# A change to a kernel

A Trainium2 kernel in raw Bass. Each change is traced through the code before it is run; then its result is given, and at the end why.

## The inputs

From the reference program:

~~~python
D_MODEL = 1024
BATCH = 1
SEQ = 256
DEPTH = 1
SSD_INNER = 2 * D_MODEL
SSD_HEAD_DIM = 64
SSD_HEADS = SSD_INNER // SSD_HEAD_DIM
SSD_GROUPS = 8
SSD_HEADS_PER_GROUP = SSD_HEADS // SSD_GROUPS
SSD_STATE = 128
SSD_CONV = 4
SSD_CHUNK = 128
SSD_CONV_DIM = SSD_INNER + 2 * SSD_GROUPS * SSD_STATE
SC_WIDTH = D_MODEL
SC_KERNEL = 3
N_EXPERTS = 64
TOP_K = 8
N_EXPERT_GROUPS = 8
TOPK_EXPERT_GROUPS = 4
D_EXPERT = 256
ROUTED_SCALE = 2.5
MOE_BLOCK = 128
LN_EPS = 1e-5
RMS_EPS = 1e-5
ALPHA = (2.0 * DEPTH) ** 0.25
BETA = (8.0 * DEPTH) ** -0.25
_IN_SIZES = (SSD_INNER, SSD_CONV_DIM, SSD_HEADS, SC_WIDTH, SC_WIDTH, SC_WIDTH, D_MODEL, D_MODEL)
IN_COLS = int(sum(_IN_SIZES))
IN_SPLITS = [int(v) for v in np.cumsum(_IN_SIZES)[:-1]]
DEPTH_2 = 2
HEAD_DIM = 64
FOX_HEADS = 8
FOX_WIDTH = FOX_HEADS * HEAD_DIM
POOL_GROUPS = 4
POOL_WINDOWS = (2, 4, 8, 16)
POOL_WIDTH = D_MODEL - FOX_WIDTH
POOL_GROUP_DIM = POOL_WIDTH // POOL_GROUPS
Q_BLOCK = 128
DECAY_LORA = 64
def setup_inputs(seed=0):
    out = dict(first_inputs(seed))
    for name, value in second_inputs(seed + 1).items():
        if name != "x":
            out[name + "_2"] = value
    return out
def setup_inputs(seed=0):
    import zlib
    import numpy as np
    out = dict(_drawn_inputs(seed))
    spreads = {}
    factors = {'ssd_conv_b': 8.0,
     'ssd_D': 7.569,
     'ssd_norm_w': 2.861,
     'hy_q_gain_2': 4.024,
     'hy_k_gain_2': 4.089,
     'rw_k_k_2': 6.462,
     'rw_ln_b_2': 6.932}
    for name, (base, spread) in spreads.items():
        noise = np.random.default_rng([zlib.crc32(name.encode()), seed]).standard_normal(out[name].shape)
        drawn = base * np.exp(spread * noise) if base else spread * noise
        out[name] = __import__('jax').numpy.asarray(drawn.astype(out[name].dtype))
    for name, factor in factors.items():
        out[name] = (out[name] * factor).astype(out[name].dtype)
    return out
~~~

## The kernel

This version passes the check below. Parts that the changes do not touch are left out, as marked.

~~~python
from contextlib import ExitStack
import numpy as np
import concourse.bass as bass
from concourse import mybir
from concourse.alu_op_type import AluOpType as ALU
ACT = mybir.ActivationFunctionType
F32 = mybir.dt.float32
F32R = mybir.dt.float32r
BF16 = mybir.dt.bfloat16
I32 = mybir.dt.int32
AX = mybir.AxisListType.X
P = 128
T = 256
D = 1024
# ... lines 15 to 22 left out
AREA = HI_KB + 8 * HIS
# ... lines 24 to 31 left out
        self.flag, self.limit, self.after, self.items, self.adds = flag, limit, after, [], 0
class Queue:
    def __init__(self, name, core):
        self.main = Count(name, core.sem("s_" + name))
        self.side = Count(name + "_if", core.sem("s_" + name + "_if"))
# ... lines 37 to 40 left out
    def do(self, after, emit):
        count = self.side if self.open else self.main
# ... lines 43 to 54 left out
    def branch(self, flag, limit, after=()):
# ... lines 56 to 62 left out
    def emit(self, eng, items, seen):
# ... lines 64 to 68 left out
        for item in items:
            if isinstance(item, Branch):
                with eng.If_cmp(self.regs[item.flag], item.limit, "IS_GT"):
                    self.emit(eng, item.items, dict(seen))
                with eng.Else():
                    for count, value in item.after:
                        eng.wait_ge(count.sem, value)
                    eng.sem_inc(self.side.sem, item.adds)
# ... lines 77 to 86 left out
    def act(self, after, out, in_, func=ACT.Copy, **kw):
        return self.do(after, lambda e: e.activation(out, in_, func, **kw))
    def tt(self, after, out, a, b, op):
        return self.do(after, lambda e: e.tensor_tensor(out, a, b, op=op))
    def ts(self, after, out, a, s1, op0, s2=None, op1=ALU.bypass, **kw):
# ... lines 92 to 128 left out
class Core:
    def __init__(self, nc, ctx, ins):
# ... lines 131 to 139 left out
        self.banks = [Bank(ctx.enter_context(nc.psum_tensor(f"ps{i}", [P, 512], F32))) for i in range(8)]
# ... lines 141 to 145 left out
    def buf(self, name, kb, shape, dt=F32):
        n = 1
        for s in shape[1:]:
            n *= s
        assert kb * 1024 + n * (2 if dt == BF16 else 4) <= 212800, (name, kb)
        return self.nc.alloc_sbuf_tensor_at(name, list(shape), dt, offset=self.base + int(kb * 1024))
    def load(self, out, in_, after=(), queue=None):
# ... lines 153 to 184 left out
class Stream:
    def __init__(self, core, plan, wts, experts):
# ... lines 187 to 189 left out
        self.lead, self.late = HIS, 0
        self.slots = [Slot(i, *p) for i, p in enumerate(plan)]
        self.next = self.nready = self.issued = 0
        at = [RING_KB + 8 * i for i in range(RING)] + [AREA + k for k in MORE] + [HI_KB + 8 * i for i in range(HIS)]
        self.raw = [core.buf(f"wraw{i}", kb, [P, SLOT]) for i, kb in enumerate(at)]
        self.lo = [core.buf(f"wlo{i}", kb, [P, SLOT], F32R) for i, kb in enumerate(at[:RING])]
        self.hi = [core.buf(f"whi{i}", HI_KB + 8 * i, [P, SLOT], F32R) for i in range(HIS)]
        self.before = [()] * len(at)
# ... lines 198 to 243 left out
        _, place, part, group = s.key
# ... lines 245 to 266 left out
        s.ready = [a, b]
    def take(self, key):
# ... lines 269 to 272 left out
        self.look(s, self.lead - self.late)
# ... lines 274 to 295 left out
KINDS = dict(f=iter(FIXED_PAIRS), s=iter(SOLOS), p=iter(PAIRS), q=iter(QUADS))
# ... lines 297 to 330 left out
def plan():
    out = []
    def add(key, tiles, split=True):
        out.append((key, tiles, split))
    def pair(key, mat, m0, nk=8, split=True):
        add(key, [(mat, P * k, m0 + P * m) for k in range(nk) for m in range(2)], split)
    def rows(key, *r0):
        add(key, [("ada", r, P * q) for r in r0 for q in range(8)], False)
    for j in range(8):
        rows(("ada", j), 1024 + P * j, P * j)
        add(("sc_ch", j), [("w_in", P * j, m0 + P * m) for m0 in (7200, 8224) for m in range(8)])
    add("dt", [("w_dt", P * k, 0) for k in range(8)])
    for i in range(4):
        pair(("B", i), "w_in", 4096 + 256 * i)
    for i in range(4):
        pair(("C", i), "w_in", 5120 + 256 * i)
    for i in range(8):
        pair(("xs", i), "w_in", 2048 + 256 * i)
# ... lines 349 to 364 stand in the diff
            rows(("ada", 20 + i // 2), *spare[12 + i // 2])
    for i in range(4):
        pair(("w_o", i), "w_o", 256 * i)
    add("router", [("w_router", P * k, 0) for k in range(4)], False)
    pair("sh_gate", "sh_gate", 0)
    pair("sh_up", "sh_up", 0)
    add("sh_down", [("sh_down", P * k, P * m) for m in range(8) for k in range(2)])
    for group in GROUPS:
        for half in range(2):
            for p in group:
                add(("expert", p, half, group), range(16), False)
        for p in group:
            add(("expert", p, 2, group), range(16), False)
    def across(key, mat, m0, split=True):
        for half in range(2):
            add((key, half), [(mat, P * k, m0 + P * m) for k in range(4 * half, 4 * half + 4) for m in range(4)], split)
# ... lines 381 to 396 left out
    for i, k0 in enumerate((4, 6, 0, 2)):
# ... lines 398 to 413 left out
def constants():
    c = {}
    c["ident"] = np.eye(P)
    c["mean"] = np.full((P, P), 1.0 / D)
# ... lines 418 to 450 left out
def layer(S, keys, x, evac, banks, nk=8, steps=2, half=None):
    K = S.core
    hi, lo, ready = x
    mts = {}
    mine = {}
    for key in keys:
        tiles = list(enumerate(S.find(key).tiles))
        n = len(tiles) // 2
        mine[key] = tiles if half is None else tiles[n * half:n * (half + 1)]
        for _, (mat, _, m0) in mine[key]:
            mts.setdefault((mat, m0), len(mts))
    for key in keys:
        s = S.find(key) if half else S.take(key)
        nt = len(mine[key])
        for n, (t, (mat, k0, m0)) in enumerate(mine[key]):
            mt, k = mts[mat, m0], k0 // P
            pairno, odd = divmod(mt, 2)
            first, last = k == 0 and odd == 0, k == nk - 1
            if first:
                bank = banks[K.turn % len(banks)]
                K.turn += 1
            after = [s.ready if n == 0 else [], bank.free if first else [], ready[k]]
            o = bank[:, T * odd:T * (odd + 1)]
            w = slice(TILE * t, TILE * (t + 1))
            if s.split:
                tok = K.pe.mm(after, (o, s.hi[:, w], hi[:, k, :], first, False), (o, s.hi[:, w], lo[:, k, :], False, False),
                              (o, s.lo[:, w], hi[:, k, :], False, last))
            else:
                tok = K.pe.mm(after, (o, s.raw[:, w], hi[:, k, :], first, last))
            if n == nt - 1:
                s.done.append(tok)
            if last and (odd == 1 or mt == len(mts) - 1):
                bank.free = evac(pairno, bank, tok)
            if S.late and n == nt // 4:
                S.look(s, S.lead)
            if (n + 1) % max(1, nt // steps) == 0:
                yield
def weave(main, side, per, jobs=()):
    jobs = iter(jobs)
    for _ in main:
        for _ in range(per):
            next(side, None)
        for job in jobs:
# ... lines 494 to 499 stand in the diff
def drain(*gens):
    for gen in gens:
        for _ in gen:
            pass
def halves(ap):
    return ap.rearrange("p (i t) -> p i t", i=2)
def split_x(K, xh, xl, k, x32, after, eng=None):
    a = K.act.act(after, xh[:, k, :], x32)
    b = (eng or K.dve).tt([a], xl[:, k, :], x32, xh[:, k, :].bitcast(F32), ALU.subtract)
    return [a, b]
class InverseRoot:
    def __init__(self, K, bank, eps):
        self.K, self.bank, self.eps = K, bank, eps
        self.cols = K.buf(f"root{K.nroot}", 8 + K.nroot / 32, [P, 2])[:, :]
        K.nroot += 1
# ... lines 515 to 524 left out
        K, b = self.K, self.bank
# ... lines 526 to 529 left out
        K, b = self.K, self.bank
        t = K.pe.mm([t, b.free], *[(b[:, P * i:P * (i + 1)], self.cols[:, i:i + 1].to_broadcast([P, P]), K.c["ident"][:, :], i == 0, True) for i in range(2)])
        return b[:, 0:T], t
def layer_norm(K, src, ready, sq, bm, bv, sq_free, out, dst=None, mean=None, gain=None):
# ... lines 534 to 548 left out
    if gain:
        _, gmean, bg, tile, spare = gain
        a = K.dve.ts([t, gmean[1]], spare, bm[:, 0:T], gmean[0], ALU.mult)
        a = K.dve.stt([a, tg], tile, bg[:, 0:T], 1.0 / D, spare, ALU.mult, ALU.subtract)
# ... lines 553 to 555 left out
    r, t = root.row(root.columns())
    late = []
    for j in range(8):
        late.append((j, K.dve.tt([t], dst[:, j, :], dst[:, j, :], r, ALU.mult)))
        if j == 3 and gain:
            tg = K.dve.tt([a, t], tile, tile, r, ALU.mult)
        if j > 1:
            out(*late[j - 2])
    bv.free = [late[7][1]]
    out(*late[6])
    out(*late[7])
    return tg if gain else t
def modulation(K, S, i, share=False):
    s = S.take(("ada", i))
    sums, late = [], []
    for h in range(2):
        j = s.tiles[8 * h][1] // P
        w, a = s.raw[:, D * h:D * (h + 1)], K.acc[:, j:j + 1]
        if share and h:
            t = K.pool.tt([s.ready, K.t_csil, K.prod_free], K.prod[:, :], w, K.csil[:, :], ALU.mult)
            late.append((j, a, t))
        else:
            t = K.dve.do([s.ready, K.t_csil, K.ada_last],
                         lambda e, w=w, a=a: e.tensor_tensor_reduce(K.scr[:, :], w, K.csil[:, :], 1.0, 0.0, ALU.mult, ALU.add, a))
            K.ada_last = [t]
            sums.append((j, t))
        s.done.append(t)
        yield
    for j, a, t in late:
        t = K.act.act([t], K.prod[:, :], K.prod[:, :], accum_out=a)
        K.prod_free = [t]
        sums.append((j, t))
    yield
    for j, t in sums:
        plus = 1.0 if j // 8 in (1, 4) else 0.0
        K.mod_ready[j] = K.dve.stt([t, K.t_par], K.mod[:, j:j + 1], K.acc[:, j:j + 1], plus, K.par[:, C_BADA + j:C_BADA + j + 1], ALU.add, ALU.add)
def first_block(K, S):
    pe, act, dve, pool = K.pe, K.act, K.dve, K.pool
    B = K.banks
    A = AREA
    h_hi = K.buf("h_hi", A, [P, 8, T], F32R)
    h_lo = K.buf("h_lo", A + 8, [P, 8, T], F32R)
    xs = K.buf("xs", A + 16, [P, 16, T])
    Bm = K.buf("Bm", A + 32, [P, 8, T])
    Cm = K.buf("Cm", A + 40, [P, 8, T])
    s_hi = K.buf("s_hi", A + 48, [P, 8, T], F32R)
    s_lo = K.buf("s_lo", A + 56, [P, 8, T], F32R)
    K.csil = csil = K.buf("csil", A + 64, [P, D])
    xT = K.buf("xT", A + 68, [P, 2, 2, T])
    CBm = K.buf("CBm", A + 72, [P, 2, 384])
    E = K.buf("E", A + 75, [P, 2, 2, 384])
    sc = K.buf("sc", A + 81, [P, 2, 2, 384])
    mask = K.buf("mask", A + 87, [P, 384])
    dtT = K.buf("dtT", A + 88.5, [P, 2, 32])
    AcsT = K.buf("AcsT", A + 88.75, [P, 2, 32])
    dt = K.buf("dt", A + 89, [32, T])
    dA = K.buf("dA", A + 90, [32, T])
    Acs = K.buf("Acs", A + 91, [32, T])
    tmp = K.buf("tmp", A + 92, [P, 4, T])
    K.scr = K.buf("scr", A + 115, [P, D], BF16)
    yb = ch = K.buf("yb", A + 100, [P, 8, T])
    gate = K.buf("gate", A + 108, [P, 2, 2, T])
    xf = K.buf("xf", A + 16, [P, 8, T])
    sq = K.buf("sq", A + 24, [P, 8, T])
    K.prod = K.buf("prod", A + 96, [P, D])
    K.prod_free = []
    t_x = K.load(xf[:, :, :], K.ins["xT"].rearrange("p (j t) -> p j t", t=T))
    setup(K)
    par, t_par, ident = K.par, K.t_par, K.c["ident"]
    K.t_csil = K.load(csil[:, :], K.ins["c"].to_broadcast([P, D]))
    S.issue(1)
    t_mask = K.load(mask[:, :], K.cst("mask"), queue=act)
    K.t_csil = act.act([K.t_csil], csil[:, :], csil[:, :], ACT.Silu)
    t = dve.tt([t_x], sq[:, 0:4, :], xf[:, 0:4, :], xf[:, 4:8, :], ALU.add)
    t = dve.tt([t], sq[:, 4:6, :], sq[:, 0:2, :], sq[:, 2:4, :], ALU.add)
    t = t_sum = pe.mm([t, K.t_cst], *[(B[0][:, 0:T], K.c["mean"][:, :], sq[:, 4 + i, :], i == 0, i == 1) for i in range(2)])
    made = [dve.tt([t], xf[:, j, :], xf[:, j, :], B[0][:, 0:T], ALU.subtract) for j in range(8)]
    mods = [modulation(K, S, j, True) for j in range(8)]
    S.lead = 1
    root = InverseRoot(K, B[7], 0)
    root.squares(xf, made, sq, [t_sum])
    next(mods[0])
    next(mods[0])
    t = root.columns()
    next(mods[0])
    r, t = root.row(t)
    rs = K.buf("rs", A + 92, [P, T])
    drain(mods[0])
    t_r = B[7].free = [dve.copy([t], rs[:, :], r)]
    h_ready = []
    for j in range(8):
        x = xf[:, j, :]
        t = dve.tt([t_r], x, x, rs[:, :], ALU.mult)
        t = dve.ts([t, K.mod_ready[8 + j], K.mod_ready[j]], x, x, K.mod[:, 8 + j:9 + j], ALU.mult, K.mod[:, j:j + 1], ALU.add)
# ... lines 650 to 652 left out
        if j < 7:
            drain(mods[j + 1])
        else:
            S.lead, S.late = HIS, 1
            S.ahead(S.find(("B", 0)).index + 1)
        tiles = [(B[m // 2][:, T * (m % 2):T * (m % 2 + 1)], slice(TILE * m, TILE * (m + 1))) for m in range(16)]
        for m, (o, w) in enumerate(tiles):
# ... lines 660 to 665 left out
    for i in range(4):
        B[i].free = [act.act([done[2 * i + 1], K.prod_free], ch[:, 2 * i:2 * i + 2, :], halves(B[i][:, :]))]
# ... lines 668 to 675 left out
        t = act.act([done, t_par], dt[:, :], bank[0:32, 0:T], ACT.Identity, bias=par[0:32, C_DTB:C_DTB + 1])
        dt_raw.append(t)
        return [t]
    def steps_dt():
        d = dt[:, :]
        u, p, z, z2 = (tmp[0:32, i, :] for i in range(4))
        t = dve.stt([dt_raw], u, d, -1.0, d, ALU.mult, ALU.min)
        t = act.act([t], u, u, ACT.Exp)
        ta = act.act([t_par], K.small[0:32, 0:1], par[0:32, C_ALOG:C_ALOG + 1], ACT.Exp)
        yield
        t = dve.ts([t], z, u, 2.0, ALU.add)
        t = dve.recip([t], z, z)
        t = dve.tt([t], z, z, u, ALU.mult)
        t = dve.tt([t], z2, z, z, ALU.mult)
        yield
# ... lines 691 to 703 stand in the diff
        tt = pe.tr([t3, K.t_cst, b.free], ident,
                   *[(b[:, 32 * i:32 * (i + 1)], d[:, P * i:P * (i + 1)]) for i in range(2)],
                   *[(b[:, 64 + 32 * i:96 + 32 * i], Acs[:, P * i:P * (i + 1)]) for i in range(2)])
        t4 = dve.copy([tt], dtT[:, :, :], b[:, 0:64].rearrange("p (i h) -> p i h", i=2))
        t5 = dve.copy([tt], AcsT[:, :, :], b[:, 64:128].rearrange("p (i h) -> p i h", i=2))
        b.free = [t4, t5]
        t_dt.append([t3, t4, t5])
        yield
    dense = [B[0], B[1], B[2]]
    drain(layer(S, ["dt"], h, evac_dt, dense, steps=1))
    late = []
    def silu_late():
        for made, o, t in late:
            made.append(act.act([t], o, o, ACT.Silu))
        late.clear()
    def conv(dst, tile0, made):
        def evac(pairno, bank, done):
            t, js = [], (2 * pairno, 2 * pairno + 1)
            src = [bank[:, T * i:T * (i + 1)] for i in range(2)]
            for i, j in enumerate(js):
                f = tile0 + j
                t.append(act.act([done, t_par], dst[:, j, :], src[i], ACT.Identity, bias=par[:, C_CONVB + f:C_CONVB + f + 1],
                                 scale=par[:, C_CONVW + 96 + f:C_CONVW + 97 + f]))
            silu_late()
            for n in range(1, 4):
                for i, j in enumerate(js):
                    k = C_CONVW + 32 * (3 - n) + tile0 + j
                    o = dst[:, j, n:T]
                    t[i] = dve.stt([t] if n == 1 else [t[i]], o, src[i][:, 0:T - n], par[:, k:k + 1], o, ALU.mult, ALU.add)
            late.extend((made, dst[:, j, :], t[i]) for i, j in enumerate(js))
            return t
        return evac
    B_made, C_made, xs_made = [], [], []
    side = weave(layer(S, [("B", i) for i in range(4)], h, conv(Bm, 16, B_made), dense, steps=1), steps_dt(), 1)
    weave(layer(S, [("C", i) for i in range(4)], h, conv(Cm, 24, C_made), dense, steps=1), side, 1)
    drain(side)
    drain(layer(S, [("xs", i) for i in range(8)], h, conv(xs, 0, xs_made), dense))
# ... lines 741 to 747 stand in the diff
            q = g % 2
            tt = pe.tr([bT.free, xs_made[2 * g], xs_made[2 * g + 1], K.t_cst], ident,
                       *[(bT[:, T * i + P * f:T * i + P * (f + 1)], xs[:, 2 * g + f, P * i:P * (i + 1)])
                         for i in range(2) for f in range(2)])
            tc = pe.mm([bC.free, B_made[g], C_made[g]],
                       (bC[:, 0:T], Bm[:, g, 0:P], Cm[:, g, :], True, True),
                       (bC[:, T:384], Bm[:, g, P:T], Cm[:, g, P:T], False, True))
            t = dve.tt([tt, t_dt, xT_free.get(g - 2)], xT[:, q, :, :].rearrange("p i (h d) -> p i h d", h=4),
                       bT[:, :].rearrange("p (i h d) -> p i h d", i=2, h=4),
                       dtT[:, :, 4 * g:4 * g + 4].unsqueeze(3).to_broadcast([P, 2, 4, 64]), ALU.mult)
            bT.free = [t]
            xT_made[g] = [t, tt]
            t = dve.tt([tc, t_mask, CB_free.get(g - 2)], CBm[:, q, :], bC[:, 0:384], mask[:, :], ALU.mult)
            bC.free = [t]
            CB_made[g] = [t]
        def decay(n):
            r, h0, bank = n % 2, 2 * n, bR[n % 2]
            tr = pe.mm([bank.free, t_dt], *[(bank[:, T * j:T * (j + 1)], ident[0:32, h0 + j:h0 + j + 1].to_broadcast([32, P]),
                                             Acs[:, :], j == 0, True) for j in range(2)])
            te = []
            for j in range(2):
                te.append(act.act([tr, E_free.get(n - 2)], E[:, r, j, 0:T], bank[:, T * j:T * (j + 1)], ACT.Relu, scale=-1.0,
                                  bias=AcsT[:, 0, h0 + j:h0 + j + 1]))
                te.append(act.act([tr, E_free.get(n - 2)], E[:, r, j, T:384], bank[:, T * j + P:T * (j + 1)], ACT.Relu,
                                  scale=-1.0, bias=AcsT[:, 1, h0 + j:h0 + j + 1]))
            bank.free = te
            E_made[n] = act.act([te], E[:, r, :, :], E[:, r, :, :], ACT.Exp, scale=-1.0)
        def score(n):
            r, g = n % 2, n // 2
            t = dve.tt([E_made[n], CB_made[g], sc_free.get(n - 2)], sc[:, r, :, :], E[:, r, :, :],
                       CBm[:, g % 2, :].unsqueeze(1).to_broadcast([P, 2, 384]), ALU.mult)
            E_free[n] = [t]
            CB_free.setdefault(g, []).append(t)
# ... lines 781 to 786 stand in the diff
                    o = bY[64 * j:64 * (j + 1), 0:T] if st == 0 else bY[64 * j:64 * (j + 1), P:T]
                    w_ = xT[:, g % 2, st, P * i + 64 * j:P * i + 64 * (j + 1)]
                    calls.append((o, w_, sc[:, r, j, 0:T] if st == 0 else sc[:, r, j, T:384], st == 0, st == 1))
            ty = pe.mm([bY.free, sc_made[n], xT_made[g]], *calls)
            sc_free[n] = [ty]
            xT_free.setdefault(g, []).append(ty)
            t = dve.stt([ty, xT_made[g]], xs[:, n, :], xs[:, n, :], par[:, C_D + n:C_D + n + 1], bY[:, 0:T], ALU.mult, ALU.add)
            bY.free = [t]
            y_made[n] = t
        E_made, sc_made = {}, {}
        group(0)
        yield
        decay(0)
        yield
        for n in range(16):
            if n + 1 < 16:
                decay(n + 1)
            score(n)
            yield
            if n:
                output(n - 1)
                yield
            if n % 2 == 0 and n + 2 < 16:
                group(n // 2 + 1)
                yield
# ... lines 812 to 817 stand in the diff
        if f < 8:
            o, i = tmp[:, f % 2, :], f // 2
            a = dve.ts([ch_made[i], st["tmp_free"]], o, ch[:, f, :], par[:, C_SCW + 16 + f:C_SCW + 17 + f], ALU.mult)
            for k in (1, 2):
                w = C_SCW + 8 * (2 - k) + f
                a = dve.stt([a], o[:, k:T], ch[:, f, 0:T - k], par[:, w:w + 1], o[:, k:T], ALU.mult, ALU.add)
            u_made.append(a)
    def evac_b(i):
        def evac(_, bank, done):
            a = dve.tt([done, u_made, st["tmp_free"]], tmp[:, 2:4, :], halves(bank[:, :]), tmp[:, 0:2, :], ALU.mult)
            for n in range(2):
                u_ready.append(split_x(K, s_hi, s_lo, 2 * i + n, tmp[:, 2 + n, :], [a], pool))
            st["tmp_free"] = u_ready[-2:]
            return [a]
        return evac
    def jobs(n, later=0, share=True):
        last, m = st["mod"], modulation(K, S, n, share)
        st["mod"] = m
        yield lambda: next(last, None)
        for _ in range(later):
            yield lambda: None
        yield lambda: next(m)
        yield lambda: (next(m), drain(last))
    st["mod"] = iter(())
# ... lines 842 to 848 stand in the diff
    def evac_sc(i):
        def evac(_, bank, done):
            yb_made[2 * i] = yb_made[2 * i + 1] = t = act.act([done, u_made], yb[:, 2 * i:2 * i + 2, :], halves(bank[:, :]))
# ... lines 852 to 858 stand in the diff
    def evac_gb(i):
        def evac(_, bank, done):
            q = i % 2
            t = act.act([done, gate_free[q]], gate[:, q, :, :], halves(bank[:, :]), ACT.Tanh, scale=0.5)
            t2 = pool.ts([t], gate[:, q, :, :], gate[:, q, :, :], 0.5, ALU.mult, 0.5, ALU.add)
            o = yb[:, 2 * i:2 * i + 2, :]
            t2 = pool.tt([t2, yb_made[2 * i]], o, o, gate[:, q, :, :], ALU.mult)
            yb_made[2 * i] = yb_made[2 * i + 1] = t2
            gate_free[q] = [t2]
            return [t]
        return evac
    def evac_ga(i):
        def evac(_, bank, done):
            o = ga[:, 2 * i:2 * i + 2, :]
            t = act.act([done, yb_made], o, halves(bank[:, :]), ACT.Tanh, scale=0.5)
            t2 = pool.ts([t], o, o, 0.5, ALU.mult, 0.5, ALU.add)
            ga_made[2 * i] = ga_made[2 * i + 1] = t2
# ... lines 876 to 890 stand in the diff
    ms, rb = B[3], [B[4], B[5]]
    y_ready = []
    yn_free = [[y_made, K.prod_free], [y_made]]
    def evac_z(g):
        def evac(_, bank, done):
            q, y = g % 2, xs[:, 2 * g:2 * g + 2, :]
            t = act.act([done, tz_free[q]], tz[:, q, :, :], halves(bank[:, :]), ACT.Silu)
            t2 = dve.tt([t, y_made], y, y, tz[:, q, :, :], ALU.mult)
            tz_free[q] = [t2]
            g_made.append(t2)
            sq_made[g] = act.act([t2, sq_free[q]], sqz[:, q, :, :], y, ACT.Square)
            return [t]
        return evac
    def mean_square(g):
        q = g % 2
        sq_free[q] = st["ms"] = pe.mm([sq_made[g], ms.free if g == 0 else []],
                                      *[(ms[:, 2 * g + i:2 * g + i + 1], sqz[:, q, f, P * i:P * (i + 1)], K.c["mean"][:, 0:1], g + i + f == 0, True)
                                        for i in range(2) for f in range(2)])
    def roots(g0, g1):
        o = r8[:, g0:g1, :]
        t = act.act([st["ms"], y_made], o, ms[:, 2 * g0:2 * g1].rearrange("p (g i) -> p g i", i=2), ACT.Sqrt, scale=4.0, bias=par[:, C_EPS:C_EPS + 1])
# ... lines 912 to 915 left out
            r_made[g] = t
    def norm_y(groups):
        for g in groups:
            if g % 2 == 0:
                b = rb[g // 2 % 2]
                t_b = pe.mm([r_made[g], b.free], *[(b[:, T * j + P * i:T * j + P * (i + 1)], r8[:, g + j, i:i + 1].to_broadcast([P, P]), ident[:, :],
                                                   i + j == 0, True) for j in range(2) for i in range(2)])
                made = []
            for i in range(2):
                f = 2 * g + i
                t = dve.stt([t_b, g_made[g], yn_free[i]], yn[:, i, :], xs[:, f, :], par[:, C_NORM + f:C_NORM + f + 1],
                            b[:, T * (g % 2):T * (g % 2 + 1)], ALU.mult, ALU.mult)
                made.append(t)
                yn_free[i] = split_x(K, y_hi, y_lo, f, yn[:, i, :], [t], pool if i else dve)
                y_ready.append(yn_free[i])
            b.free = made
# ... lines 932 to 949 stand in the diff
    m_hi = K.buf("m_hi", A, [P, 8, T], F32R)
    m_lo = K.buf("m_lo", A + 8, [P, 8, T], F32R)
    m_ready = []
    def evac_ssd(pairno):
        def evac(_, bank, done):
            out = []
            for i in range(2):
                j = 2 * pairno + i
                t = dve.tt([done, ga_made[j]], ga[:, j, :], bank[:, T * i:T * (i + 1)], ga[:, j, :], ALU.mult)
                out.append(t)
                t = dve.tt([t, yb_made[j]], ga[:, j, :], ga[:, j, :], yb[:, j, :], ALU.add)
                m_ready.append(split_x(K, m_hi, m_lo, j, ga[:, j, :], [t], pool))
            return out
        return evac
    xa = K.buf("xa", A + 16, [P, 8, T])
    v = K.buf("v", A + 24, [P, 8, T])
# ... lines 966 to 969 left out
    for i in range(4):
        weave(layer(S, [("ssd_out", 2 * i), ("ssd_out", 2 * i + 1)], (y_hi, y_lo, y_ready), evac_ssd(i), dense, nk=16), (), 0, jobs(20 + i, 1, False))
    drain(st["mod"])
    t_xa = act.act([t_xa], xa[:, :, :], xa[:, :, :], ACT.Copy, scale=ALPHA)
    v_ready = []
    def evac_o(pairno, bank, done):
        for i in range(2):
            j = 2 * pairno + i
            v_ready.append(dve.stt([done, t_xa, K.mod_ready[16 + j]], v[:, j, :], bank[:, T * i:T * (i + 1)],
                                   K.mod[:, 16 + j:17 + j], xa[:, j, :], ALU.mult, ALU.add))
# ... lines 980 to 983 left out
    B[6].free = [t_gb]
    for i in range(4):
        drain(layer(S, [("w_o", i)], (m_hi, m_lo, m_ready), lambda _, b, d, i=i: evac_o(i, b, d), dense))
    for i in range(RING, RING + 4):
        S.before[i] = m_ready
    S.late = 0
# ... lines 990 to 995 left out
def moe(K, S, x1, x1_ready, x1_mean, norm):
    pe, act, dve = K.pe, K.act, K.dve
    B, A, R = K.banks, AREA, AREA + 56
# ... lines 999 to 1005 left out
    n_hi = K.buf("n_hi", A + 16, [P, 2, D], F32R)
    n_lo = K.buf("n_lo", A + 32, [P, 2, D], F32R)
# ... lines 1008 to 1011 left out
    def out_h2(j, t):
        t = act.act([t, K.mod_ready[32 + j], K.mod_ready[24 + j]], h2[:, j, :], v2[:, j, :], ACT.Identity,
                    scale=K.mod[:, 32 + j:33 + j], bias=K.mod[:, 24 + j:25 + j])
        h2_ready.append(t)
        h2_split.append(split_x(K, h2_hi, h2_lo, j, h2[:, j, :], [t]))
    layer_norm(K, x1, x1_ready, sq2, B[3], B[4], [], out_h2, dst=v2, mean=x1_mean)
# ... lines 1018 to 1083 left out
    st = {}
# ... lines 1085 to 1092 left out
    drain(layer(S, ["sh_gate"], (h2_hi, h2_lo, h2_split), evac_gate, two))
    drain(layer(S, ["sh_up"], (h2_hi, h2_lo, h2_split), evac_up, two))
# ... lines 1095 to 1125 left out
    S.order, S.order_ready = order, [t1]
# ... lines 1127 to 1155 left out
    for n, (_, k0, m0) in enumerate(s.tiles):
        m, k = m0 // P, k0 // P
# ... lines 1158 to 1171 left out
    y_hi = K.buf("ye_hi", A + 24, [P, 2, D], F32R)
    y_lo = K.buf("ye_lo", A, [P, 2, D], F32R)
# ... lines 1174 to 1234 left out
    def down(q, ws):
        out, w = [], P // len(ws)
        for n in range(2):
            b, o = B[5 + n], slice(512 * n, 512 * (n + 1))
            t = pe.mm([b.free, made["hmT"], [s.ready for s in ws]],
                      *[(b[w * e:w * (e + 1), :], hmT[:, k, w * e:w * (e + 1)], s.raw[:, D * k + 512 * n:D * k + 512 * (n + 1)],
                         k == 0, k == 1) for k in range(2) for e, s in enumerate(ws)])
# ... lines 1242 to 1261 left out
    for i, g in enumerate(GROUPS):
# ... lines 1263 to 1278 left out
        before = dict(free), [list(flat(b.free)) for b in B]
# ... lines 1280 to 1302 left out
    for j in range(8):
        v_ready.append(dve.stt([made["acc"], t_x1, K.mod_ready[40 + j]], v3[:, j, :], acc[j // 2][:, T * (j % 2):T * (j % 2 + 1)],
                               K.mod[:, 40 + j:41 + j], x1[:, j, :], ALU.mult, ALU.add))
# ... lines 1306 to 1311 left out
    after = [made["acc"]] + [s.done for s in S.user[RING:]]
# ... lines 1313 to 1315 left out
def layer_across(S, keys, x, evac, banks):
    K = S.core
    hi, lo, ready = x
    mine = [banks[(K.turn + i) % len(banks)] for i in range(2)]
    K.turn += 2
    for n, key in enumerate(keys):
# ... lines 1322 to 1339 left out
class Rms:
    def __init__(self, K, total, sq, r=None, gain=None, hi=None, lo=None):
        self.K, self.total, self.sq, self.r, self.gain, self.hi, self.lo = K, total, sq, r, gain, hi, lo
        self.ready = [None] * 8
        self.done = []
    def pair(self, n, x, ready, after=(), eng=None):
        K = self.K
# ... lines 1347 to 1362 left out
    def finish(self, bank, parts):
        root = InverseRoot(self.K, bank, 1)
        for n, p in enumerate(parts):
# ... lines 1366 to 1385 left out
def fox_norm(K):
    A = AREA
    spare = K.buf("f_spare", A + 48, [P, 2, 2, T])
    return Rms(K, spare[:, 0, :, :], spare[:, 1, :, :], K.buf("f_r", A + 56, [P, T])[:, :], C_MIX,
               K.buf("f_hi", A, [P, 8, T], F32R), K.buf("f_lo", A + 8, [P, 8, T], F32R))
def fox(K, S, x2, x2_ready, after, norm, out):
    pe, act, dve, pool = K.pe, K.act, K.dve, K.pool
    B, A = K.banks, AREA
    par, ident = K.par, K.c["ident"]
    dense = B[0:5]
# ... lines 1396 to 1421 left out
    st = {}
# ... lines 1423 to 1447 left out
        for _ in range(4):
            yield
        b = B[7]
        tt = pe.tr([t, b.free], ident, *[(b[:, 8 * i:8 * (i + 1)], c[:, P * i:P * (i + 1)]) for i in range(2)])
# ... lines 1452 to 1472 left out
    drain(layer(S, [("q", 0)], h, later(evac_qk(0)), dense), layer(S, ["hy_f"], h, later(evac_f), dense, steps=1))
    rms()
    evac = evac_qk(0)
    side = steps_c()
    side = weave(layer(S, [("q", 1)], h, lambda n, b, d: evac(1, b, d), dense), side, 1)
    side = weave(layer(S, [("k", 0), ("k", 1)], h, evac_qk(1), dense), side, 1)
# ... lines 1479 to 1502 left out
    def attention():
        spans = ((0, P, 0), (P, 384, 1))
        p_made = {}
        def scores(j):
# ... lines 1507 to 1515 left out
            for e in range(2):
# ... lines 1517 to 1524 left out
                for a, z, i in spans:
                    t2 = dve.do([made[i]], lambda e_, l=l, a=a, z=z, i=i, m=m: e_.tensor_reduce(m[:, i:i + 1], l[:, a:z], AX, ALU.max, negate=True))
                    sums.append(act.act([t2], l[:, a:z], l[:, a:z], ACT.Exp, bias=m[:, i:i + 1], accum_out=m[:, 2 + i:3 + i]))
# ... lines 1528 to 1571 left out
    norm_qk = chained(side, qk_norm())
    weave(layer_across(S, [("v", 0), ("v", 1)], h, evac_v, dense), norm_qk, 1)
    drain(norm_qk)
    pl_ready = []
    def pooled():
        for g in range(4):
            b = dense[K.turn % 3]
# ... lines 1579 to 1586 left out
    def mixed():
        s = S.take("pool")
        for g in range(4):
            b = dense[K.turn % 3]
# ... lines 1591 to 1602 left out
    def project(n):
        s = S.take(("hy_out", n))
        for t, (_, k0, m0) in enumerate(s.tiles):
            k, m = k0 // P, m0 // P
# ... lines 1607 to 1622 left out
    S.lo_engines = (pool,)
    side = attention()
    next(side)
    dense = B[0:3]
    fill = chained(layer(S, [("og", 0)], h, evac_og, dense, steps=4), layer_across(S, [("u", 0), ("u", 1)], h, evac_u, dense), pooled(),
                   layer(S, [("og", 1)], h, lambda _, b, d: evac_og(1, b, d), dense, steps=4), mixed(), project(0), project(1))
    for n, _ in enumerate(fill):
        if n % 3 == 2:
            next(side, None)
    drain(side)
    drain(project(2), project(3))
    S.lo_engines = (dve,)
    return x2, x_ready
def ffn_norm(K, n):
    A = AREA
    spare = K.buf(f"g{n}_spare", A + 16, [P, 2, 2, T])
    return Rms(K, spare[:, 0, :, :], spare[:, 1, :, :], K.buf(f"g{n}_r", A + 24, [P, T])[:, :], C_FFN + 8 * n,
               K.buf(f"g{n}_hi", A, [P, 8, T], F32R), K.buf(f"g{n}_lo", A + 8, [P, 8, T], F32R))
def ffn(K, S, n, x, x_ready, norm, out, after=()):
    pe, act, dve, pool = K.pe, K.act, K.dve, K.pool
    B, A = K.banks, AREA
    dense = B[0:4]
# ... lines 1645 to 1652 left out
    st = {}
    waiting = []
    K.turn += (3 - K.turn) % 4
    late, last = [], []
    def rest():
# ... lines 1658 to 1661 left out
        for m, t in late:
# ... lines 1663 to 1666 left out
        late.clear()
    def evac(m, bank, done):
        rest()
        t = dve.tt([done, st["r"], sg_free[m % 2], after], sg[:, m % 2, :, :], halves(bank[:, :]), twice, ALU.mult)
        late.append((m, t))
# ... lines 1672 to 1680 left out
    for m in range(22):
        drain(layer(S, [("gate_up", n, m)], h, later(m), dense))
# ... lines 1683 to 1695 left out
    ready = [None] * 8
    drain(layer(S, [("down", n, i) for i in range(11)], (m_hi, m_lo, m_ready), evac_down, dense, nk=22))
    return x, ready
def rwkv_norm(K):
    spare = K.buf("r_spare", AREA + 32, [P, 2, 2, T])
    return Rms(K, spare[:, 0, :, :], spare[:, 1, :, :])
def rwkv(K, S, x, x_ready, norm, out):
    pe, act, dve, pool = K.pe, K.act, K.dve, K.pool
    B, A, Q = K.banks, AREA, RING_KB + 8 * NARROW
    par, ident = K.par, K.c["ident"]
    dense = B[0:4]
# ... lines 1707 to 1719 left out
    kkn = [K.buf(f"kkn{i}", kb, [P, 2 * T]) for i, kb in enumerate((A + 108.25, A + 38))]
    sq = K.buf("r_sq", A + 34, [P, 2, T])
    tmp = [[K.buf(f"r_tmp{i}{q}", kb + 2 * q, [P, 2 * T]) for q in range(2)] for i, kb in enumerate((A + 48, A + 112))]
# ... lines 1723 to 1738 left out
    (rr, t_r), _ = norm.finish(B[7], [norm.total[:, 0, :], norm.total[:, 1, :], norm.sq[:, 0, :], norm.sq[:, 1, :]])
# ... lines 1740 to 1749 left out
    def mix(c, after=()):
# ... lines 1751 to 1755 left out
    def halve(c, after=()):
# ... lines 1757 to 1770 left out
    B[7].free = [h_made]
    drain(mix("a"), mix("k"))
    st = {}
    S.lead = 1
# ... lines 1775 to 1790 left out
    drain(layer(S, ["wa1"], product("w"), evac_lora(0, ACT.Tanh), dense, steps=1, half=0))
    drain(layer(S, ["wa1"], product("a"), evac_lora(1, ACT.Copy), dense, steps=1, half=1))
    t_low1 = last()
    drain(layer(S, ["wa2"], (lora, None, [low_made[0]]), evac_sig(lambda j: quads(sig[:, j, :]), C_W0, sig_made), dense, nk=1, steps=1, half=0))
    drain(layer(S, ["wa2"], (lora[:, 1:2, :], None, [low_made[1]]), evac_sig(lambda j: both(bk, j, 1, 1), C_A0, a_made), dense, nk=1, steps=1, half=1))
# ... lines 1796 to 1801 left out
    drain(mix("r"))
# ... lines 1803 to 1809 left out
    drain(halve("r", t_low1), mix("v"))
# ... lines 1811 to 1863 left out
    drain(layer(S, [("rw_k", 0)], product("k"), evac_k(0), dense))
    for n in range(3):
        part = layer(S, [("rw_k", n + 1)], product("k"), evac_k(n + 1), dense, steps=8)
        side = prepare(n)
        for i, _ in enumerate(part):
            if i in (1, 3):
                next(side)
# ... lines 1871 to 1881 left out
    UV = K.buf("UV", A + 96, [P, 4, D])
    bv = K.buf("bv", A, [P, 2, D])
    g = K.buf("r_g", A + 8, [P, 2, D])
# ... lines 1885 to 1912 left out
    prod = K.buf("r_prod", Q + 8, [P, 1024])
# ... lines 1914 to 1917 left out
    every, upper, second = slice(0, P), [slice(0, 32), slice(64, 96)], [slice(32, 64), slice(96, P)]
    t_TT = []
    def turn(after, out, out_dims, in_, in_dims, rows):
        return dve.do(after, lambda e: e.transpose(out.rearrange(out_dims)[rows], in_.rearrange(in_dims)[rows]))
    def pairs_of_tokens():
# ... lines 1923 to 1940 left out
        for rows in (every, *second):
            half = 32 * (rows is not every)
            t = turn([lt_made, kappa, t], Zb[:, :, :], "p s t -> p t s", LT[:, :, :, half:half + 32], "p i h t -> p t (i h)", rows)
        st["Z"] = t
        yield
    def invert():
        t = [st["unit"], st["Z"]]
        for j in range(31):
            m, n = 31 - j, j + 1
            o = prod[:, 0:m * n].rearrange("p (i c) -> p i c", i=m)
# ... lines 1951 to 1953 left out
        t11 = turn([t], T11[:, :, :], "p h s -> p s h", Tm[:, :, :], "p m s -> p s m", every)
        t = [t11, st["zero"]]
        for rows in (every, *upper):
            half = 32 * (rows is every)
            t = turn([t], TT[:, :, half:half + 32], "p h t -> p t h", Tm[:, :, :], "p t s -> p t s", rows)
# ... lines 1959 to 1976 left out
    def beside(main, *sides):
        for i, _ in enumerate(main):
            for side, start, per in sides:
                for _ in range(int(per * (i + 1 - start)) - int(per * (i - start)) if i >= start else 0):
                    next(side, None)
# ... lines 1982 to 2006 left out
    bkT = [K.buf(f"bkT{c}", kb, [P, 8, P]) for c, kb in enumerate((A + 112, Q + 12, Q + 16))]
# ... lines 2008 to 2021 left out
    R0 = K.buf("R0", Q + 8, [P, D])
# ... lines 2023 to 2052 left out
    lnw, lnb = (K.buf(n, A + 24 + kb, [P, D]) for n, kb in (("lnw", 0), ("lnb", 4)))
# ... lines 2054 to 2058 left out
    def gate():
        s = S.take("g2")
        for i in range(2):
            for n in range(2):
                bank = spot()
                t, calls = slice(P * i, P * (i + 1)), []
                for k in range(2):
                    w = slice(D * k + 512 * n, D * k + 512 * (n + 1))
# ... lines 2067 to 2079 left out
    y = K.buf("r_y", A + 32, [P, 2, D])
    ysq = K.buf("ysq", A + 112, [P, D])
# ... lines 2082 to 2084 left out
    y_made, y_sq = [[None, None], [None, None]], [[], []]
    def weighed(i, half, after):
        o = slice(512 * half, 512 * (half + 1))
        rows = slice(0, P) if i == 0 else vr(2)
        y_sq[i].append(act.act([y_made[i][half], after], ysq[rows, o], y[rows, i, o], ACT.Square))
        y_made[i][half] = [pool.tt([y_made[i][half], gw_made[i], y_sq[i]], y[rows, i, o], y[rows, i, o], g[rows, i, o], ALU.mult)]
    def normed(i, half):
# ... lines 2092 to 2099 left out
        t = dve.tt([t, y_made[i][half]], per(yi), per(yi), std.unsqueeze(2).to_broadcast([P, 8, 64]), ALU.mult)
# ... lines 2101 to 2132 left out
    part = layer(S, [("rw_r", 0)], product("r"), evac_r(0), B[0:4], steps=8)
    side = prepare(3)
    for i, _ in enumerate(part):
        if i in (1, 3):
            next(side)
    S.ahead(S.find(("rw_r", 3)).index + 1)
    mixing = mix("g", [beta, kappa])
    beside(layer(S, [("rw_r", 1)], product("r"), evac_r(1), B[0:4], steps=8), (inverse, 0, 1), (mixing, 0, 1))
    for n in range(2, 4):
        beside(layer(S, [("rw_r", n)], product("r"), evac_r(n), B[0:4], steps=8), (inverse, 0, 0.5))
# ... lines 2143 to 2145 left out
    drain(bonus_steps)
# ... lines 2147 to 2152 left out
    t_ln = [K.load(o[:, :], K.ins["rw_ln"][n:n + 1, :].to_broadcast([P, D]), after=t_v, queue=act) for n, o in enumerate((lnw, lnb))]
    ring.pop()
    first = chained(values(0), products(1, st["rk"], dve))
    beside(layer(S, ["g1"], product("g"), evac_gl, B[7:8], steps=8), (levels, 0, 1), (centered, 0, 1), (more, 1, 1), (first, 3, 1))
# ... lines 2157 to 2159 left out
    drain(levels, centered, more)
# ... lines 2161 to 2164 left out
    def fill(c, place):
        for gen, n in filler.get((c, place), ()):
            for _ in range(n):
                next(gen, None)
    for c in range(4):
# ... lines 2170 to 2207 left out
        for half in range(2):
# ... lines 2209 to 2212 left out
            if c < 3:
                b.free = t = act.act([t, t_W], y[vr(c), i, o], b[vr(c), :])
                y_made[i][half] = [y_made[i][half], t]
# ... lines 2216 to 2239 left out
    rows, after = vr(3), [[], []]
    for half in range(2):
        for n, eng in ((half, act), (1 - half, dve)):
            b, o = ry(3, n), slice(512 * n, 512 * (n + 1))
            if eng is act:
                t = act.act([st["y", n], after[n]], ysq[rows, o], b[rows, :], ACT.Square)
                y_sq[1].append(t)
            else:
                t = dve.tt([st["y", n], after[n], gw_made[1]], y[rows, 1, o], b[rows, :], g[rows, 1, o], ALU.mult)
                y_made[1][n] = [y_made[1][n], t]
            after[n] = b.free = [after[n], t]
    for _ in zip(normed(1, 0), normed(1, 1)):
        pass
    for half in range(2):
        drain(back[0][half], back[1][half])
# ... lines 2255 to 2261 left out
    S.lead = HIS
    drain(layer(S, [("rw_o", i) for i in range(4)], (o_hi, o_lo, o_ready), evac_out, B[0:4]))
# ... lines 2264 to 2267 left out
def pack(i):
    f = np.float32
    z = lambda r, c: np.zeros((r, c), f)
    mats = {
        "ada": i["w_ada"][0].T,
        "w_in": i["w_in"][0],
        "w_dt": np.concatenate([i["w_in"][0][:, 6144:6176], z(D, 96)], axis=1),
        "w_sc_out": i["w_sc_out"][0],
# ... lines 2276 to 2279 left out
        "w_f": np.concatenate([i["hy_w_in_2"][0][:, 2048:2056], z(D, 120)], axis=1),
        "pool_w": i["hy_pool_w_2"][0].reshape(512, P),
        "hy_out": i["hy_w_out_2"][0],
        "rw_w1": np.concatenate([i["rw_w1_2"][0], z(D, 64)], axis=1),
        "rw_w2": np.concatenate([i["rw_w2_2"][0], z(64, D)], axis=0),
        "rw_a1": np.concatenate([i["rw_a1_2"][0], z(D, 64)], axis=1),
        "rw_a2": np.concatenate([i["rw_a2_2"][0], z(64, D)], axis=0),
        "rw_g1": np.concatenate([i["rw_g1_2"][0], z(D, 96)], axis=1),
        "rw_g2": np.concatenate([i["rw_g2_2"][0], z(96, D)], axis=0),
# ... lines 2289 to 2302 left out
    for _, tiles, _ in slots:
        n = len(tiles)
        out = wts[at:at + n * P * P].reshape(P, n, P)
        for t, (m, r, c) in enumerate(tiles):
# ... lines 2307 to 2309 left out
    for e in range(N_EXPERTS):
        up = np.concatenate([i["w_gate"][0][e], i["w_up"][0][e]], axis=1)
        experts[e, 0:2] = up.reshape(2, 4, P, 512).transpose(0, 2, 1, 3).reshape(2, P, SLOT)
        experts[e, 2] = i["w_down"][0][e].reshape(2, P, D).transpose(1, 0, 2).reshape(P, SLOT)
# ... lines 2314 to 2350 left out
def setup(K):
    con = constants()
    K.c = {}
    K.ccol = {}
    at = 0
    for n in CONST:
        K.ccol[n] = (at, con[n].shape[1])
        at += con[n].shape[1]
    K.cst = lambda n: K.ins["cst"][:, K.ccol[n][0]:K.ccol[n][0] + K.ccol[n][1]]
    n = NPAR + sum(con[n].shape[1] for n in STAY)
    K.par = K.buf("par", 0, [P, n + sum(LATE_COLS.values())])
    K.t_par = K.load(K.par[:, 0:n], K.ins["par"][:, 0:n])
    K.t_cst = [K.t_par]
    at = NPAR
    for n in STAY:
        K.c[n] = K.par[:, at:at + con[n].shape[1]]
        at += con[n].shape[1]
    for n in LATE:
        K.c[n] = K.par[:, at:at + LATE_COLS[n]]
        at += LATE_COLS[n]
    assert at * 4 <= 8 * 1024
    K.acc = K.buf("acc", 9, [P, 48])
    K.mod = K.buf("mod", 9.25, [P, 48])
    K.small = K.buf("small", 9.5, [P, 64])
    K.mod_ready = [None] * 48
    K.nroot = 0
    K.ada_last = []
def setup_late(K):
    n = NPAR + sum(K.c[m].shape[1] for m in STAY)
    K.t_late = K.load(K.par[:, n:], K.ins["par"][:, n:], queue=K.act)
def program(nc, ins, out):
    with ExitStack() as ctx:
        K = Core(nc, ctx, ins)
        S = Stream(K, plan(), ins["wts"], ins["experts"])
        x, ready, after, norm = moe(K, S, *first_block(K, S), fox_norm(K))
        first, mix, second = ffn_norm(K, 0), rwkv_norm(K), ffn_norm(K, 1)
        x, ready = fox(K, S, x, ready, after, norm, first.pair)
        x, ready = ffn(K, S, 0, x, ready, first, lambda n, x, t: mix.pair(n, x, t, eng=K.dve if n == 3 else K.pool))
        x, ready, after = rwkv(K, S, x, ready, mix, second.pair)
# ... lines 2390 to 2394 left out
def kernel(**inputs):
# ... lines 2396 to 2406 left out
    return np.ascontiguousarray(got.transpose(2, 1, 0)).reshape(1, T, D)
~~~

## The check

Each version is built for the chip and then run in the instruction-level simulator with its race detector on. The run must end, and the outputs must be finite and agree with the reference within bounds. A version can fail by a data race, a semaphore race, a deadlock, NaN or inf, wrong values, a read of memory that it has not written, or a refusal by the build. The simulator fills memory that was never written with NaN and refuses most reads of bytes that still belong to an earlier tile. The race detector takes semaphore waits and drains, with what follows from them, as order. Queue order serves between TensorE's matmuls and transposes, except in the row-tile case below; on another engine it does not order a compute instruction's write after an earlier compute instruction's read, whatever the distance. It also counts as data races, when nothing orders them, two engines on one PSUM bank and 32-partition quadrant, reads included; two matmuls from different row tiles of one tiling mode into one bank and quadrant; and two Pool instructions in which different Q7 cores both read or both write the same 16 partitions, the cores being counted from each operand's start partition. A wait on an engine's compute instruction covers its earlier compute instructions. Most reads of SBUF or PSUM bytes last written under another tensor's name are refused, padding included.

## Change 1, to the kernel above

~~~diff
--- before.py
+++ after.py
@@ -349,16 +349,18 @@
     spare = [[2048 + 256 * j, 2048 + 256 * j + P] for j in range(4)]
     spare += [[4096 + P * j, 3072 + P * j] for j in range(8)]
     spare += [[5120 + 256 * j, 5120 + 256 * j + P] for j in range(4)]
-    for j, (what, mat, m0) in enumerate((("sc_b", "w_in", 6176), ("sc_out", "w_sc_out", 0), ("gb", "w_in", 10272))):
+    for what, mat, m0 in (("sc_b", "w_in", 6176), ("sc_out", "w_sc_out", 0), ("gb", "w_in", 10272)):
         for i in range(4):
             pair((what, i), mat, m0 + 256 * i)
-            rows(("ada", 8 + 4 * j + i), *spare[4 * j + i])
     for i in range(2):
         pair(("ga", i), "w_in", 9248 + 256 * i)
+        rows(("ada", 8 + i), *spare[i])
     for i in range(8):
         pair(("z", i), "w_in", 256 * i)
+        rows(("ada", 10 + i), *spare[2 + i])
     for i in range(2, 4):
         pair(("ga", i), "w_in", 9248 + 256 * i)
+        rows(("ada", 16 + i), *spare[8 + i])
     for i in range(8):
         add(("ssd_out", i), [("w_ssd_out", P * k, P * m) for k in range(8 * (i % 2), 8 * (i % 2) + 8) for m in (i - i % 2, i - i % 2 + 1)])
         if i % 2:
@@ -494,6 +496,11 @@
             job()
             break
     return side
+def every(n, gen):
+    for _ in gen:
+        for _ in range(n - 1):
+            yield
+        yield
 def chained(*gens):
     for gen in gens:
         yield from gen
@@ -691,13 +698,13 @@
         t = dve.ts([t], p, z2, 2.0 / 17, ALU.mult)
         for c in (15, 13, 11, 9, 7, 5, 3):
             t = dve.stt([t], p, p, 2.0 / c, z2, ALU.add, ALU.mult)
-        yield
+            if c in (11, 3):
+                yield
         t = dve.stt([t], p, p, 2.0, z, ALU.add, ALU.mult)
         t = dve.stt([t], d, d, 0.0, p, ALU.max, ALU.add)
         t1 = dve.ts([t, ta], dA[:, :], d, K.small[0:32, 0:1], ALU.mult, -1.0, ALU.mult)
         t2 = dve.fill([t], z2, 0.0)
         t3 = dve.do([t1, t2], lambda e: e.tensor_tensor_scan(Acs[:, :], dA[:, :], z2, 0.0, ALU.add, ALU.add))
-        yield
         yield
         yield
         b = B[7]
@@ -741,7 +748,7 @@
     silu_late()
     y_made = [None] * 16
     def ssd():
-        bT, bC, bR, bY = B[3], B[4], [B[5], B[6]], B[7]
+        bT, bC, bR = B[3], B[4], [B[5], B[6]]
         xT_made, xT_free, CB_made, CB_free = {}, {}, {}, {}
         E_free, sc_free = {}, {}
         def group(g):
@@ -781,6 +788,7 @@
             sc_made[n] = [t]
         def output(n):
             r, g, i = n % 2, n // 2, n % 2
+            bY = (B[7], B[2])[r]
             calls = []
             for st in range(2):
                 for j in range(2):
@@ -812,6 +820,7 @@
         output(15)
         yield
     side = ssd()
+    dense = [B[0], B[1]]
     u_ready, u_made = [], []
     st = dict(tmp_free=[t_dt])
     def conv3(f):
@@ -842,7 +851,7 @@
     conv3(0)
     conv3(1)
     for i in range(4):
-        weave(layer(S, [("sc_b", i)], h, evac_b(i), dense, steps=4), side, 1, jobs(8 + i))
+        weave(layer(S, [("sc_b", i)], h, evac_b(i), dense, steps=4), side, 1)
         conv3(2 * i + 2)
         conv3(2 * i + 3)
     yb_made = [None] * 8
@@ -852,7 +861,7 @@
             return [t]
         return evac
     for i in range(4):
-        weave(layer(S, [("sc_out", i)], (s_hi, s_lo, u_ready), evac_sc(i), dense, steps=4), side, 1, jobs(12 + i))
+        weave(layer(S, [("sc_out", i)], (s_hi, s_lo, u_ready), evac_sc(i), dense, steps=4), side, 1)
     ga = K.buf("ga", A + 48, [P, 8, T])
     ga_made = [None] * 8
     gate_free = [[], []]
@@ -876,15 +885,16 @@
             return [t]
         return evac
     for i in range(4):
-        weave(layer(S, [("gb", i)], h, evac_gb(i), dense, steps=4), side, 1, jobs(16 + i))
+        weave(layer(S, [("gb", i)], h, evac_gb(i), dense, steps=4), side, 1)
+    K.prod = K.buf("prod2", A + 96, [P, D])
     for i in range(2):
-        weave(layer(S, [("ga", i)], h, evac_ga(i), dense, steps=4), side, 1)
-    drain(side, st["mod"])
+        weave(layer(S, [("ga", i)], h, evac_ga(i), dense, steps=4), side, 1, jobs(8 + i))
+    drain(side)
     tz = K.buf("tz", A + 32, [P, 2, 2, T])
     sqz = K.buf("sqz", A + 36, [P, 2, 2, T])
     yn = K.buf("yn", A + 40, [P, 2, T])
     r8 = K.buf("r8", A + 42, [P, 8, 2])
-    K.prod = K.buf("prod2", A + 44, [P, D])
+    K.prod = K.buf("prod3", A + 44, [P, D])
     y_hi = K.buf("y_hi", A + 68, [P, 16, T], F32R)
     y_lo = K.buf("y_lo", A + 84, [P, 16, T], F32R)
     tz_free, sq_free, sq_made, g_made, r_made = [[y_made], [y_made]], [[y_made], [y_made]], {}, [], {}
@@ -932,18 +942,17 @@
             yield
     side = iter(())
     for g in range(8):
-        weave(layer(S, [("z", g)], h, evac_z(g), dense), side, 1)
+        weave(layer(S, [("z", g)], h, evac_z(g), dense, steps=4), every(2, side), 1, jobs(10 + g))
         if g:
             mean_square(g - 1)
         if g == 5:
             roots(0, 4)
             side = norm_y(range(4))
-    st["mod"] = iter(())
     for i in range(2, 4):
         if i == 3:
             roots(4, 8)
             side = chained(side, norm_y(range(4, 8)))
-        weave(layer(S, [("ga", i)], h, evac_ga(i), dense, steps=4), side, 1)
+        weave(layer(S, [("ga", i)], h, evac_ga(i), dense, steps=4), side, 1, jobs(16 + i))
         if i == 2:
             mean_square(7)
     drain(side)
~~~

### Trace

1. The diff in order.
   - `plan()`: the twelve `ada` slots 8..19 leave `sc_b`, `sc_out` and `gb` and go after `ga` 0..1, `z` 0..7 and `ga` 2..3. Tiles come from `spare`.
   - New module function `every(n, gen)`.
   - `steps_dt`: the yields move.
   - `ssd`: `bY` becomes `(B[7], B[2])[r]`, and `dense` shrinks to `[B[0], B[1]]`.
   - `sc_b`, `sc_out`, `gb`: jobs removed.
   - `K.prod` is rebound to `prod2` at A+96 before `ga` 0..1, which get `jobs(8 + i)`.
   - `drain(side, st["mod"])` becomes `drain(side)`, and `K.prod` becomes `prod3` at A+44.
   - `z` gets `steps=4`, `every(2, side)` and `jobs(10 + g)`. The reset of `st["mod"]` goes. `ga` 2..3 get `jobs(16 + i)`.

2. Plan indices. `spare` holds 4+8+4 = 16 entries. `ga` 0,1 use spare[0], [1] for ada 8, 9. `z` 0..7 use spare[2..9] for ada 10..17. `ga` 2,3 use spare[10], [11] for ada 18, 19. The `ssd_out` rows keep spare[12..15] for ada 20..23. Every ada row keeps its old number. Consumption order: each layer takes its own slot before its first yield, and the second job takes the ada slot, so the takes follow the plan. The ring's lookahead lines are left out. This closes.

3. `steps_dt`. The loop c = 15..3 now yields at 11 and at 3. The yield after the loop goes, and one of the later yields goes. The instructions and their waits are unchanged. The generator is woven into B and C and then `drain(side)` finishes it before `ssd` begins, so `t_dt` is filled. Closed.

4. Does B[2] as `bY` collide with a dense layer? At output(1), r = 1 and `bY` = B[2]. Its `free` was set by the last `conv` evac that used it, whose returned `t` holds the two last DVE `stt` tokens. Each follows the ACT read of the same bank through its wait. `pe.mm([bY.free, ...])` waits for these. From the rebinding on, layers use `banks[K.turn % 2]`, which is B[0] or B[1] only. Output(3) waits on the `stt` of output(1) through `bY.free = [t]`. Both the h = 0 and h = 1 halves lie in that one bank and are written by TensorE with 128 contraction rows, so no two row tiles meet. Closed.

5. Does `ssd` finish before its buffers are reused? Its yields are 2 at the start, 16 after scores, 15 after outputs, 7 after groups and 1 at the end: 41. `sc_b`, `sc_out` and `gb` give 4 yields for each of 12 layers, which is 48. So it is exhausted before `ga`, and `prod2` at A+96..100 lies between `tmp` (A+92..96) and `yb` (A+100..108). The Pool writes `prod2` before ACT reads it when both use that name. The first Pool write waits for `K.prod_free`, the last ACT on the old `prod`. The name is clean for ada 8.

6. The job sequence of `modulation(..., share=True)`. Resume 1: DVE reduction for h = 0, then yield. Resume 2: `K.pool.tt(..., K.prod[:, :], w, K.csil[:, :], ALU.mult)`, then yield. Resume 3: `K.act.act([t], K.prod[:, :], K.prod[:, :], accum_out=a)`, then yield. Resume 4: the `stt` into `K.mod`. `jobs(n)` yields `next(last)`, then `next(m)`, then `next(m), drain(last)`. So at the end of `jobs(n)` the generator `m` has done resumes 1 and 2 only; its ACT pass is left for the next call of `jobs`.

7. By hand for `ga` 0 and 1. `layer` with `steps=4` on 16 tiles yields 4 times, and `weave` runs one job per yield, so all three jobs run.
   - `jobs(8)`: last is empty, m = mod 8. Resumes 1 and 2: Pool writes `prod2` (A+96).
   - `jobs(9)`: resume 3 of mod 8, ACT reads `prod2`. This is correct. Then mod 9 runs resumes 1 and 2, where Pool waits for `prod_free` and writes `prod2`, and mod 8 is drained.

   After `ga` 1, mod 9 stands between its Pool product and its ACT sum.

8. What comes next? The old line was `drain(side, st["mod"])`, which would have run resumes 3 and 4 of the last mod while `K.prod` still named the buffer that Pool wrote. The new line is `drain(side)`. Then `K.prod = K.buf("prod3", A + 44, [P, D])`. Does the pending generator hold the old tensor? In `modulation` only `w` and `a` are locals; `late.append((j, a, t))` stores the column and the token, not the product buffer. The ACT line evaluates `K.prod[:, :]` when it is resumed.

9. `z` 0: `jobs(10)` takes `last = st["mod"]`, which is mod 9. At the first yield, `next(last, None)` emits the ACT pass with in and out `prod3[:, :]`, bytes A+44..A+48. Who has written `prod3`? The only writers up to the end of this layer are resume 2 of mod 10, which is the third job of the same layer, and this ACT's own output. The Pool write is emitted later and waits for `K.prod_free`, which is this very ACT token. So at the read, no write under the name `prod3` exists.

10. What do those bytes hold? `Cm` is at A+40 with [P, 8, T] float32, 8 KiB, A+40..A+48. Its groups 4..7 fill A+44..A+48, last written by the convolution and SiLU under the name `Cm`. `tz` is A+32..36, `sqz` A+36..40, `yn` A+40..42 and `r8` just above A+42, so none of them writes there. The read therefore meets bytes last written under another tensor's name, which the check refuses. If it were let through, `acc` for the second row of ada 9 would sum `Cm` values and one column of `mod` would be wrong.

11. Is this read also unordered, so that a race could come first? `Cm` was read by TensorE in `group(7)` and written by ACT. ACT's own `evac_ga(1)` waited for a later TensorE token than `group(7)`, and a wait on an engine's compute instruction covers its earlier compute instructions. So the write over `Cm` is ordered after the matmuls. The SiLU writes of `Cm` were waited for by TensorE through `C_made[g]`, so they are ordered too. No race at this place.

12. The remaining places. `yn_free` takes `K.prod_free` as it stands after `ga` 1, mod 8's ACT token, while mod 9's Pool product is later; `y_lo` (A+84..100) overlaps `prod2`, and its first writes come in `norm_y` after `z` 5. By then mod 9's product has been waited for by the ACT pass of step 9. `prod3` itself, A+44..48, is below `ga` (A+48) and is free of `z` temporaries. From mod 10 on, the Pool write and ACT read use the same name. `every(2, side)` advances the side at every second yield; a new wrapper for each g does not close the inner generator, and the final `drain(side)` runs the rest. Global `every` is shadowed by a local in `rwkv`, which is harmless. The last mod, 19, is taken up by `jobs(20, 1, False)`, and `K.prod` is not rebound there.

13. Weighing. Banks, plan indices and step counts hold on the printed lines. The certain fault is the pipeline crossing the rebinding of `K.prod`: Pool writes `prod2`, ACT reads `prod3`. It occurs on every schedule, early in `z` 0, before any value could be compared. The forecast is a refused read of bytes that still belong to `Cm`; wrong values would be the second choice, if the read were not refused.

Verdict before the run: it reads memory that it has not written, or goes out of bounds (chance of passing: 4 in 100).

### Result

The version read memory that it had not written, or went out of bounds.

~~~text
RuntimeError: Attempt to read data for sbuf tensor prod3_112 (id: 70) accessed memory that's potentially conflicting with
  - Cm_79 (line 151, 
~~~

## Trying a fix

Steps 8 to 10 found this: the refused read of `prod3_112`, on bytes conflicting with `Cm_79`, is mod 9's ACT pass. The message is cut after "line 151". Mod 9 must finish before `K.prod` is rebound; draining there also puts its ACT token into `yn_free`.

~~~diff
--- before.py
+++ after.py
@@ -890,5 +890,5 @@
     for i in range(2):
         weave(layer(S, [("ga", i)], h, evac_ga(i), dense, steps=4), side, 1, jobs(8 + i))
-    drain(side)
+    drain(side, st["mod"])
     tz = K.buf("tz", A + 32, [P, 2, 2, T])
     sqz = K.buf("sqz", A + 36, [P, 2, 2, T])
~~~

Mod 9 now reads `prod2`, and `jobs(10)` meets an exhausted generator, which `next(last, None)` and `drain` accept. The first Pool write to `prod3` waits for mod 9's ACT token, which follows `evac_ga(1)` and so the last matmul on `Cm`. From mod 10 to mod 19 the name stays `prod3`. The remaining risk is a fault in the left-out ring lines, or one around `prod2`, that the refusal hid. Chance of passing: 86 in 100.

The patched version passed the check.

The run confirms that finishing mod 9 before the rebinding removes the refusal, and that the check raised no further fault; the patched version was not run on a chip. It cures the fault. The patch restores the old drain line, so mod 9's ACT sum and `K.mod` update are emitted before `z` 0 and no longer among its instructions; the rest of the change stays. `modulation` still looks up `K.prod` on resumption, so a rebinding while a sum is pending would need the same drain, or a local name that keeps the buffer.

## Why change 1 failed

The deciding rule is the check's: most reads of bytes last written under another tensor's name are refused. Before the change, `drain(side, st["mod"])` finished the pending sum before the rebinding. The code also shows real harm on a chip (not run): the second row of ada 9, j = 19, would get a sum of `Cm` values, and `K.mod` column 19 feeds `evac_o`.

The trace in hindsight. Steps 6 to 9 decided it, and they hold: the generator pauses between the Pool product and the ACT sum, `late` keeps the column and the token but not the buffer. Recounted: 2 + 16 + 15 + 7 + 1 = 41 `ssd` yields against 48 layer yields; three jobs fit in four yields; `Cm` spans 8 KiB, so A+44..48 holds groups 4 to 7. The message confirms step 10's owner of the bytes. Step 2 rested on left-out lookahead lines of the ring; the patched version keeps that plan, and the check raised nothing there. The bank change of step 4 and `every` of step 12 also stand in the patched version. Step 12's remark on `yn_free` changes with the patch: the list now takes mod 9's ACT token.

To carry over. When a change moves or removes a drain of a paused generator, or rebinds an attribute while one is paused, list which shared attributes it reads after resuming, such as `K.prod`, and whether any is rebound between its write and its read.
